# A change to a kernel

A Trainium2 kernel in Tile. Each change is traced through the code before it is run; then its result is given, and at the end why.

## The reference

~~~python
import math
import jax, jax.numpy as jnp
from jax import lax
import numpy as np
D_MODEL = 2048
BATCH = 1
SEQ = 1024
DEPTH = 1
ATT_HEADS = 8
ATT_QK_DIM = 64
ATT_V_DIM = 2 * ATT_QK_DIM
D_ATT = ATT_HEADS * ATT_V_DIM
D_ATT_QK = ATT_HEADS * 2 * ATT_QK_DIM
Q_BLOCK = 128
D_SSM = D_MODEL // 2
SSM_GROUP = 16
SSM_GROUPS = D_SSM // SSM_GROUP
SSM_STATE = 64
DT_MIN = 1e-3
DT_MAX = 1e-1
IN_SIZES = (D_ATT_QK, D_ATT_QK, D_ATT, D_ATT, D_SSM, D_SSM, D_MODEL, D_MODEL)
N_IN = sum(IN_SIZES)
RMS_EPS = 1e-6
kernel_name = "hybrid_diffattn_s5_gated_block"
def rms_norm(x, gain):
    xf = x.astype(jnp.float32)
    y = xf * lax.rsqrt(jnp.mean(xf * xf, axis=-1, keepdims=True) + RMS_EPS)
    return (y * gain.astype(jnp.float32)).astype(x.dtype)
def lambda_init_fn(layer_idx):
    return 0.8 - 0.6 * math.exp(-0.3 * layer_idx)
def diff_attention(q, k, v, lam):
    bsz, seq = q.shape[0], q.shape[1]
    n_blocks = seq // Q_BLOCK
    scale = ATT_QK_DIM ** -0.5
    q_blocks = q.reshape(bsz, n_blocks, Q_BLOCK, ATT_HEADS, 2, ATT_QK_DIM).swapaxes(0, 1)
    k_pos = jnp.arange(seq)
    def one_block(args):
        q_blk, blk = args
        s = jnp.einsum('bqhcd,bkhcd->bhcqk', q_blk, k).astype(jnp.float32) * scale
        q_pos = blk * Q_BLOCK + jnp.arange(Q_BLOCK)
        causal = k_pos[None, :] <= q_pos[:, None]
        s = jnp.where(causal, s, -jnp.inf)
        p = jax.nn.softmax(s, axis=-1)
        w = p[:, :, 0] - lam * p[:, :, 1]
        return jnp.einsum('bhqk,bkhe->bqhe', w.astype(v.dtype), v)
    out = lax.map(one_block, (q_blocks, jnp.arange(n_blocks)))
    return out.swapaxes(0, 1).reshape(bsz, seq, ATT_HEADS, ATT_V_DIM)
def s5_branch(u, lam_re, lam_im, log_dt, b_re, b_im, c_re, c_im, d_skip, w_glu, b_glu):
    f32 = jnp.float32
    bsz, seq, _ = u.shape
    uf = u.astype(f32).reshape(bsz, seq, SSM_GROUPS, SSM_GROUP)
    dt = jnp.exp(log_dt.astype(f32))[:, None]
    lr = lam_re.astype(f32)
    li = lam_im.astype(f32)
    mag = jnp.exp(lr * dt)
    ab_re = mag * jnp.cos(li * dt)
    ab_im = mag * jnp.sin(li * dt)
    nr = ab_re - 1.0
    ni = ab_im
    den = lr * lr + li * li
    coef_re = (nr * lr + ni * li) / den
    coef_im = (ni * lr - nr * li) / den
    br = b_re.astype(f32)
    bi = b_im.astype(f32)
    bb_re = coef_re[..., None] * br - coef_im[..., None] * bi
    bb_im = coef_re[..., None] * bi + coef_im[..., None] * br
    bu_re = jnp.einsum('bsgc,gpc->bsgp', uf, bb_re)
    bu_im = jnp.einsum('bsgc,gpc->bsgp', uf, bb_im)
    a_re = jnp.broadcast_to(ab_re[None, None], (1, seq, SSM_GROUPS, SSM_STATE))
    a_im = jnp.broadcast_to(ab_im[None, None], (1, seq, SSM_GROUPS, SSM_STATE))
    def combine(e1, e2):
        a1r, a1i, b1r, b1i = e1
        a2r, a2i, b2r, b2i = e2
        return (a2r * a1r - a2i * a1i,
                a2r * a1i + a2i * a1r,
                a2r * b1r - a2i * b1i + b2r,
                a2r * b1i + a2i * b1r + b2i)
    _, _, xs_re, xs_im = lax.associative_scan(combine, (a_re, a_im, bu_re, bu_im), axis=1)
    y = (jnp.einsum('bsgp,gcp->bsgc', xs_re, c_re.astype(f32))
         - jnp.einsum('bsgp,gcp->bsgc', xs_im, c_im.astype(f32)))
    y = y.reshape(bsz, seq, D_SSM) + d_skip.astype(f32) * u.astype(f32)
    y = jax.nn.gelu(y.astype(u.dtype))
    return y * jax.nn.sigmoid(y @ w_glu + b_glu)
def setup_inputs(seed: int = 0) -> dict:
    key = jax.random.key(seed)
    ks = jax.random.split(key, 24)
    f32 = jnp.float32
    L = DEPTH
    def nrm(k, shape, std):
        return jax.random.normal(k, shape, f32) * std
    n_idx = jnp.arange(SSM_STATE, dtype=f32)
    lam_re = -0.5 + nrm(ks[10], (L, SSM_GROUPS, SSM_STATE), 0.01)
    lam_im = math.pi * n_idx[None, None, :] + nrm(ks[11], (L, SSM_GROUPS, SSM_STATE), 0.01)
    log_dt = jax.random.uniform(ks[12], (L, SSM_GROUPS), f32,
                                minval=math.log(DT_MIN), maxval=math.log(DT_MAX))
    return {
        "x": jax.random.normal(ks[0], (BATCH, SEQ, D_MODEL), f32),
        "ln_gain": 1.0 + nrm(ks[1], (L, D_MODEL), 0.02),
        "w_in": nrm(ks[2], (L, D_MODEL, N_IN), D_MODEL ** -0.5),
        "q_norm_gain": 1.0 + nrm(ks[3], (L, ATT_QK_DIM), 0.02),
        "k_norm_gain": 1.0 + nrm(ks[4], (L, ATT_QK_DIM), 0.02),
        "lambda_q1": nrm(ks[5], (L, ATT_QK_DIM), 0.1),
        "lambda_k1": nrm(ks[6], (L, ATT_QK_DIM), 0.1),
        "lambda_q2": nrm(ks[7], (L, ATT_QK_DIM), 0.1),
        "lambda_k2": nrm(ks[8], (L, ATT_QK_DIM), 0.1),
        "subln_gain": 1.0 + nrm(ks[9], (L, ATT_V_DIM), 0.02),
        "ssm_lambda_re": lam_re,
        "ssm_lambda_im": lam_im,
        "ssm_log_dt": log_dt,
        "ssm_b_re": nrm(ks[13], (L, SSM_GROUPS, SSM_STATE, SSM_GROUP), (2.0 * SSM_GROUP) ** -0.5),
        "ssm_b_im": nrm(ks[14], (L, SSM_GROUPS, SSM_STATE, SSM_GROUP), (2.0 * SSM_GROUP) ** -0.5),
        "ssm_c_re": nrm(ks[15], (L, SSM_GROUPS, SSM_GROUP, SSM_STATE), (2.0 * SSM_STATE) ** -0.5),
        "ssm_c_im": nrm(ks[16], (L, SSM_GROUPS, SSM_GROUP, SSM_STATE), (2.0 * SSM_STATE) ** -0.5),
        "ssm_d": 1.0 + nrm(ks[17], (L, D_SSM), 0.1),
        "w_glu": nrm(ks[18], (L, D_SSM, D_SSM), D_SSM ** -0.5),
        "b_glu": nrm(ks[19], (L, D_SSM), 0.01),
        "w_proj_att": nrm(ks[20], (L, D_ATT, D_MODEL), D_ATT ** -0.5),
        "w_proj_ssm": nrm(ks[21], (L, D_SSM, D_MODEL), D_SSM ** -0.5),
        "w_out": nrm(ks[22], (L, D_MODEL, D_MODEL), D_MODEL ** -0.5),
    }
def reference(x, ln_gain, w_in, q_norm_gain, k_norm_gain, lambda_q1, lambda_k1, lambda_q2,
              lambda_k2, subln_gain, ssm_lambda_re, ssm_lambda_im, ssm_log_dt, ssm_b_re,
              ssm_b_im, ssm_c_re, ssm_c_im, ssm_d, w_glu, b_glu, w_proj_att, w_proj_ssm, w_out):
    bsz, seq, _ = x.shape
    splits = [int(s) for s in np.cumsum(IN_SIZES)[:-1]]
    for l in range(DEPTH):
        lam_init = lambda_init_fn(l)
        h = rms_norm(x, ln_gain[l])
        proj = h @ w_in[l]
        q, k, v, z_att, u, z_ssm, g_att, g_ssm = jnp.split(proj, splits, axis=-1)
        q = rms_norm(q.reshape(bsz, seq, ATT_HEADS, 2, ATT_QK_DIM), q_norm_gain[l])
        k = rms_norm(k.reshape(bsz, seq, ATT_HEADS, 2, ATT_QK_DIM), k_norm_gain[l])
        v = v.reshape(bsz, seq, ATT_HEADS, ATT_V_DIM)
        lam = (jnp.exp(jnp.sum(lambda_q1[l].astype(jnp.float32) * lambda_k1[l].astype(jnp.float32)))
               - jnp.exp(jnp.sum(lambda_q2[l].astype(jnp.float32) * lambda_k2[l].astype(jnp.float32)))
               + lam_init)
        attn = diff_attention(q, k, v, lam)
        attn = rms_norm(attn, subln_gain[l]) * (1.0 - lam_init)
        y_att = attn.reshape(bsz, seq, D_ATT) * jax.nn.silu(z_att)
        y_ssm = s5_branch(u, ssm_lambda_re[l], ssm_lambda_im[l], ssm_log_dt[l], ssm_b_re[l],
                          ssm_b_im[l], ssm_c_re[l], ssm_c_im[l], ssm_d[l], w_glu[l], b_glu[l])
        y_ssm = y_ssm.astype(x.dtype) * jax.nn.silu(z_ssm)
        merged = (jax.nn.sigmoid(g_att) * (y_att @ w_proj_att[l])
                  + jax.nn.sigmoid(g_ssm) * (y_ssm @ w_proj_ssm[l]))
        x = x + merged @ w_out[l]
    return x
_drawn_inputs = setup_inputs
def setup_inputs(seed=0):
    import zlib
    import numpy as np
    out = dict(_drawn_inputs(seed))
    spreads = {}
    factors = {'ln_gain': 4.846,
     'q_norm_gain': 8.0,
     'k_norm_gain': 8.0,
     'lambda_q1': 200.0,
     'lambda_q2': 3.864,
     'lambda_k2': 5.941,
     'subln_gain': 38.651,
     'ssm_lambda_re': 64.0,
     'ssm_lambda_im': 61.696,
     'ssm_log_dt': 62.12,
     'ssm_b_re': 64.0,
     'ssm_b_im': 64.0,
     'ssm_c_re': 64.0,
     'ssm_c_im': 64.0,
     'ssm_d': 4.386,
     'b_glu': 186.821}
    for name, (base, spread) in spreads.items():
        noise = np.random.default_rng([zlib.crc32(name.encode()), seed]).standard_normal(out[name].shape)
        drawn = base * np.exp(spread * noise) if base else spread * noise
        out[name] = __import__('jax').numpy.asarray(drawn.astype(out[name].dtype))
    for name, factor in factors.items():
        out[name] = (out[name] * factor).astype(out[name].dtype)
    return out
~~~

## The kernel

This version passes the check below. Parts that the changes do not touch are left out, as marked.

~~~python
import itertools
import math
from contextlib import ExitStack
import concourse.bass as bass
import concourse.tile as tile
from concourse import mybir
from concourse._compat import with_exitstack
from concourse.masks import make_identity
F32 = mybir.dt.float32
F32R = mybir.dt.float32r
I32 = mybir.dt.int32
AF = mybir.ActivationFunctionType
ALU = mybir.AluOpType
AX = mybir.AxisListType
PSUM = bass.MemoryType.PSUM
DRAM = bass.MemoryType.DRAM
P = 128
S = 1024
DM = 2048
H = 8
KT = DM // P
NT = S // P
G = 64
CH = 16
NST = 64
TC = 8
NPAIR = G // 2
NP = 1
WT = 512
TAIL = 3
FILL = (10, 9, 10, 9, 10, 9, 10, 9)
KINDS = (("q", 0, 4), ("k", 4, 8), ("v", 8, 12), ("za", 12, 16), ("u", 16, 20), ("zs", 20, 24),
         ("ga", 24, 32), ("gs", 32, 40))
ORDER = (4, 0, 5, 1, 6, 2, 7, 3)
LAG_T = 3.1
LAG_V = 4.5
LAG_S = 0.6
EPS = 1e-6
PACE = 27
WARM = 56
LAM_INIT = 0.8 - 0.6 * math.exp(-0.3 * 0)
NEG = -1.0e30
C_LNG = 0
C_GQ = C_LNG + KT
C_GK = C_GQ + 1
C_SUB = C_GK + 1
C_BGLU = C_SUB + 1
C_LRE = C_BGLU + 8
C_LIM = C_LRE + NPAIR
C_LDT = C_LIM + NPAIR
C_D = C_LDT + NPAIR
N_SMALL = C_D + NPAIR
@with_exitstack
def hybrid_block(ctx: ExitStack, tc: tile.TileContext, x_t, x_n, w_t, w_v, w_glu, w_pa, w_ps,
                 w_out, small, lams, ssm_bc, out):
    nc = tc.nc
    V, A, Q, T, D = nc.vector, nc.scalar, nc.gpsimd, nc.tensor, nc.sync
    def after(ins, other):
        tc.add_manual_dep(ins.ins, other.ins.name,
                          mybir.DependencyInfo(mybir.DependencyClass.Sync, mybir.DependencyReason.DATA),
                          reason="order of loads")
    const = ctx.enter_context(tc.tile_pool(name="const", bufs=1))
    dram = ctx.enter_context(tc.tile_pool(name="dram", bufs=1, space=DRAM))
    wps = []
    def w_s(n, k):
        return w_v[n - 8, k] if 8 <= n < 12 else w_t[n - 4 * (n >= 12), k]
    def split(hi, lo, src, eng=None):
        A.activation(hi, src, AF.Copy)
        (eng or V).tensor_tensor(lo, src, hi.bitcast(F32), ALU.subtract)
    def load_w(src, n, eng=None, pool=None):
        pool, bufs = (wps[0], 2) if pool is None else (pool, 4)
        raw = pool.tile([P, n, WT // n], F32, name="w_raw", tag="w_raw", bufs=bufs)
        D.dma_start(raw, src)
        hi = pool.tile([P, n, WT // n], F32R, name="w_hi", tag="w_hi")
        lo = pool.tile([P, n, WT // n], F32R, name="w_lo", tag="w_lo")
        split(hi, lo, raw, eng)
        return hi, lo
    def newton_rsqrt(pool, y, v, n):
        s = pool.tile(list(v.shape), F32, name=n + "_s", tag=n + "_s", bufs=1)
        yi = y.bitcast(I32)
        V.tensor_scalar(yi, v.bitcast(I32), 1, None, ALU.arith_shift_right)
        V.tensor_scalar(yi, yi, -1.0, float(0x5F3759DF), ALU.mult, ALU.add)
        for _ in range(4):
            V.tensor_tensor(s, y, y, ALU.mult)
            V.tensor_tensor(s, s, v, ALU.mult)
            V.tensor_scalar(s, s, -0.5, 1.5, ALU.mult, ALU.add)
            V.tensor_tensor(y, y, s, ALU.mult)
    def exact_exp(pool, out_, x, n):
        sh = list(x.shape)
        xc = pool.tile(sh, F32, name=n + "xc")
        kf = pool.tile(sh, F32, name=n + "kf")
        r = pool.tile(sh, F32, name=n + "r")
        p = pool.tile(sh, F32, name=n + "p")
        ki = pool.tile(sh, I32, name=n + "ki")
# ... lines 95 to 110 left out
    def exact_sincos(pool, sn, cs, th, n):
        sh = list(th.shape)
        def new(m):
            return pool.tile(sh, F32, name=n + m)
# ... lines 115 to 155 left out
    def cmul(eng, ore, oim, are, aim, bre, bim, t1, t2):
        eng.tensor_tensor(t1, are, bre, ALU.mult)
        eng.tensor_tensor(t2, aim, bim, ALU.mult)
        eng.tensor_tensor(ore, t1, t2, ALU.subtract)
        eng.tensor_tensor(t1, are, bim, ALU.mult)
        eng.tensor_tensor(t2, aim, bre, ALU.mult)
        eng.tensor_tensor(oim, t1, t2, ALU.add)
    sm = const.tile([P, N_SMALL], F32, name="sm")
    ident = const.tile([P, P], F32, name="ident")
    idr = const.tile([P, P], F32R, name="idr")
    maskr = const.tile([P, P], F32R, name="maskr")
    ones2 = const.tile([P, 2], F32, name="ones2")
    sel = const.tile([P, 160], F32R, name="sel")
    gqk = const.tile([P, 1], F32, name="gqk")
    sub8 = const.tile([P, 1], F32, name="sub8")
    nlam = const.tile([P, 1], F32, name="nlam")
    rstd = const.tile([P, NT], F32, name="rstd")
    pad = const.tile([P, 16], F32, name="pad")
    V.memset(pad, 0.0)
    d_k = dram.tile([H, P, S], F32, name="d_k")
    d_qs = [dram.tile([H, P, S], F32, name=f"d_q{i}") for i in range(2)]
    d_ks = [dram.tile([H, P, S], F32, name=f"d_k{i}") for i in range(2)]
    d_vs = [dram.tile([H, P, S], F32, name=f"d_v{i}") for i in range(2)]
    d_x = dram.tile([8, P, S], F32, name="d_x")
    d_u = dram.tile([8, P, S], F32, name="d_u")
    d_p = dram.tile([40, 4, P, 512], F32, name="d_p")
    d_za = dram.tile([H, P, S], F32, name="d_za")
    d_zs = dram.tile([8, P, S], F32, name="d_zs")
    d_ga = dram.tile([KT, P, S], F32, name="d_ga")
    d_gs = dram.tile([KT, P, S], F32, name="d_gs")
    d_yg = dram.tile([8, P, S], F32, name="d_yg")
    d_ys = [dram.tile([8, P, S], F32, name=f"d_ys{i}") for i in range(2)]
    d_ps = dram.tile([KT, P, S], F32, name="d_ps")
    d_o = dram.tile([H, P, S], F32, name="d_o")
    d_row = dram.tile([1, S], F32, name="d_row")
    d_rk = dram.tile([16, S], F32, name="d_rk")
    d_f = dram.tile([H, S], F32, name="d_f")
    d_kz = dram.tile([NPAIR, 32, 256], F32, name="d_kz")
# ... lines 194 to 199 left out
    with tc.tile_pool(name="mk", bufs=1) as mk:
        maskt = mk.tile([P, P], F32, name="maskt")
# ... lines 202 to 209 left out
    def act_half(pool, loader):
        ah = [pool.tile([P, 512], F32R, name="ah", tag=f"ah{k}") for k in range(8)]
        al = [pool.tile([P, 512], F32R, name="al", tag=f"al{k}") for k in range(8)]
        for k in range(8):
            loader(k, ah[k], al[k])
        return ah, al
    def run(steps):
        for _ in steps:
            pass
    def proj_steps(src, a, ps, eng=None, pool=None):
        ah, al = a
        for k in range(8):
            if k % 4 == 0:
                wh, wl = load_w(src[:, k:k + 4], 4, eng, pool)
            for n, (w, b) in enumerate(((wh, ah), (wh, al), (wl, ah))):
                yield T.matmul(ps, lhsT=w[:, k % 4], rhs=b[k], start=(k == 0 and n == 0),
                               stop=(k == 7 and n == 2))
    def bank(pool, tag="pc"):
        return lambda: pool.tile([P, 512], F32, name="pc", tag=tag)
    def ps_tile(t, ct, a, psum, blocks):
        tk = slice(t * 512, (t + 1) * 512)
        ps = psum()
        z = ev.tile([P, 512], F32, name="z", tag="z")
# ... lines 233 to 245 left out
    def branch_weights():
        def blocks():
            for n in range(2 * KT):
                for b in range(2):
                    yield load_w(w_ps[n % KT, :, 4 * b:4 * b + 4], 4, Q if n < 2 * KT - TAIL else V)
        it = blocks()
        queue = [next(it)]
        def take():
            queue.append(next(it, None))
            return queue.pop(0)
        return take
    def finished(src, t):
        def ld(k, hi, lo):
            for d_, s_ in zip((hi, lo), src):
                D.dma_start(d_.bitcast(F32), s_[k, :, t * 512:(t + 1) * 512])
        return ld
    A11, S2, S1, S3, A12, A22, S4 = range(7)
    act = ctx.enter_context(tc.tile_pool(name="act", bufs=1, side="right"))
    with ExitStack() as pa_ctx:
        wp = pa_ctx.enter_context(tc.tile_pool(name="wp", bufs=1, side="right"))
        post = pa_ctx.enter_context(tc.tile_pool(name="post", bufs=1, side="right"))
        hp_ctx = ExitStack()
        hpool = hp_ctx.enter_context(tc.tile_pool(name="hpool", bufs=1))
        acc = pa_ctx.enter_context(tc.tile_pool(name="acc", bufs=4, space=PSUM))
        sps_ctx = ExitStack()
        sps = sps_ctx.enter_context(tc.tile_pool(name="sps", bufs=1, space=PSUM))
        def pair_steps(src, w):
            blocks = []
            for i in range(4):
                raw = wp.tile([P, 512], F32, name="w_raw", tag="w_raw", bufs=5)
# ... lines 276 to 278 left out
            def value(x, y):
                t = wp.tile([P, 512], F32, name="value", tag="value", bufs=2)
                V.tensor_tensor(t, x, y, ALU.add)
                return t
            def parts(i, t):
                hi = wp.tile([P, 512], F32R, name="w_hi", tag=f"w_hi{i}")
                lo = wp.tile([P, 512], F32R, name="w_lo", tag=f"w_lo{i}")
                split(hi, lo, t)
                w[i] = (hi, lo)
# ... lines 288 to 304 left out
        def load_pair(src):
            w = {}
            run(pair_steps(src, w))
            return w
        def prepare(rows):
            for j in range(4):
                a21, a22 = rows[j][:, 512:1024], rows[4 + j][:, 512:1024]
                V.tensor_tensor(a21, a21, a22, ALU.subtract)
        def set_steps(rows, a, steps):
            hs, ls = a
            one, two = slice(0, 512), slice(512, 1024)
            def parts(i, j, x, g=None):
                pool, t = (act, 4 * i + j) if i < 2 else (hpool, f"{i}{j}")
                hi, lo = (pool.tile([P, 512], F32R, name=n, tag=f"{n}{t}") for n in ("ah", "al"))
                hs[i][j], ls[i][j] = hi, lo
                if g is None:
                    split(hi, lo, x)
                else:
                    A.activation(hi, x, AF.Copy, scale=g)
                    V.scalar_tensor_tensor(lo, x, g, hi.bitcast(F32), ALU.mult, ALU.subtract)
# ... lines 325 to 348 left out
        def new_set():
            return [None] * 7, [None] * 7
        def build_set(rows, steps):
            a = new_set()
            run(set_steps(rows, a, steps))
            return a
        def plain_blocks(rows, gain):
            blocks = {}
            for tag, k, t in ((S3, 0, 0), (A12, 0, 1), (A22, 4, 0), (S4, 4, 1)):
                for j in range(k, k + 4):
                    c = slice(t * 512, (t + 1) * 512)
                    D.dma_start(rows[j][:, c], x_t[:, j, c])
                    m = f"{tag}{j % 4}"
                    hi, lo = (hpool.tile([P, 512], F32R, name=y, tag=f"{y}{m}") for y in ("ah", "al"))
                    A.activation(hi, rows[j][:, c], AF.Copy, scale=gain(j))
                    V.scalar_tensor_tensor(lo, rows[j][:, c], gain(j), hi.bitcast(F32), ALU.mult, ALU.subtract)
                    blocks[k // 4, t, j % 4] = hi, lo
                yield blocks
        def plain_pair(n, steps):
            src = w_s(n, 0)
            def weights(i):
                raw = wp.tile([P, 512], F32, name="w_raw", tag="w_raw", bufs=5)
                D.dma_start(raw, src[:, i])
                hi, lo = (wp.tile([P, 512], F32R, name=x, tag=f"{x}{3 + i}") for x in ("w_hi", "w_lo"))
                split(hi, lo, raw)
                return hi, lo
# ... lines 375 to 377 left out
            ps = {o: acc.tile([P, 512], F32, name="acc", tag="acc") for o in ((0, 0), (1, 0), (0, 1), (1, 1))}
            for k, t in ((0, 0), (0, 1), (1, 0), (1, 1)):
# ... lines 380 to 382 left out
                for c in range(2):
                    if t == 0 and c == 1:
                        w[k, 1] = weights(at[k, 1])
                    for j in range(4):
                        hi, lo = blocks[k, t, j]
                        wh, wl = (x[:, j * P:(j + 1) * P] for x in w[k, c])
                        for m, (x, y) in enumerate(((wh, hi), (wh, lo), (wl, hi))):
                            T.matmul(ps[c, t], lhsT=x, rhs=y, start=(k == 0 and j == 0 and m == 0),
                                     stop=(k == 1 and j == 3 and m == 2), skip_group_check=True)
                    if k == 1:
                        st = post.tile([P, 512], F32, name="ps", tag="p1", bufs=2)
                        A.activation(st, ps[c, t], AF.Copy)
                        D.dma_start(d_p[n, out[c, t]], st)
        def gain(k):
            return sm[:, C_LNG + k:C_LNG + k + 1]
        def products(ps, i, a, w, start):
            hs, ls = a
            wh, wl = w[i]
            for j in range(4):
                c = slice(j * P, (j + 1) * P)
                for n, (x, y) in enumerate(((wh, hs), (wh, ls), (wl, hs))):
                    T.matmul(ps, lhsT=x[:, c], rhs=y[i][j], start=(start and j == 0 and n == 0),
                             stop=(j == 3 and n == 2), skip_group_check=True)
        pending = []
        def finish():
            if pending:
                pending.pop()()
        def pair(w, a, out11, out21, out22, out12):
            def bank():
                return acc.tile([P, 512], F32, name="acc", tag="acc")
            pa = bank()
            products(pa, A11, a, w, True)
            p1 = post.tile([P, 512], F32, name="p1", tag="p1", bufs=2)
            A.activation(p1, pa, AF.Copy)
            pb = bank()
            products(pb, S2, a, w, True)
            u2 = post.tile([P, 512], F32, name="u2", tag="u2", bufs=2)
            A.activation(u2, pb, AF.Copy)
# ... lines 421 to 423 left out
            pc = bank()
            products(pc, S1, a, w, True)
            V.tensor_tensor(pc, pc, p1, ALU.subtract)
            products(pb, S3, a, w, False)
            u3 = post.tile([P, 512], F32, name="u3", tag="u3")
            A.activation(u3, pb, AF.Copy)
            out22(pc, u3)
            def rest():
                products(pb, A22, a, w, False)
                out21(pb, p1)
                products(pc, S4, a, w, False)
                out12(pc, u2)
            pending.append(rest)
        def part(n, a, k, w=None):
            def copied(ps):
                st = post.tile([P, 512], F32, name="ps", tag="u3")
                A.activation(st, ps, AF.Copy)
                D.dma_start(d_p[n, 0], st)
            def done(i, op):
                def f(ps, u):
                    V.tensor_tensor(u, ps, u, op)
                    D.dma_start(d_p[n, i], u)
                return f
            pair(w or load_pair(w_s(n, k)), a, copied, done(1, ALU.add), done(2, ALU.subtract),
                 done(3, ALU.subtract))
        def whole(n, a, k, done, qp, rbc=None, w=None):
            at = ((0, 0), (0, 1), (1, 1), (1, 0))
            qs = {}
            if rbc is None:
                for i in range(4):
                    qs[i] = qp.tile([P, 512], F32, name="q", tag="q")
                    D.dma_start(qs[i], d_p[n, i])
            def other(i):
                if i not in qs:
                    c = i // 2
                    q = qp.tile([P, S], F32, name="q", tag="xr", bufs=8)
                    for t in range(2):
                        m = 2 * c + (t if c == 0 else 1 - t)
                        qs[m] = q[:, t * 512:(t + 1) * 512]
                        D.dma_start(qs[m], d_p[n, m])
                    V.tensor_tensor(q, q, rbc, ALU.mult)
                return qs[i]
            e = Q if rbc is None else V
            def first(ps):
                q = other(0)
                V.tensor_tensor(q, ps, q, ALU.add)
                done(*at[0], q)
            def second(ps, u):
                e.tensor_tensor(u, u, other(1), ALU.add)
                V.tensor_tensor(u, ps, u, ALU.add)
                done(*at[1], u)
            def taken(i):
                def f(ps, u):
                    e.tensor_tensor(u, u, other(i), ALU.subtract)
                    V.tensor_tensor(u, ps, u, ALU.subtract)
                    done(*at[i], u)
                return f
            pair(w or load_pair(w_s(n, k)), a, first, second, taken(2), taken(3))
        U = range(16, 20)
        rb_ctx = ExitStack()
        rbc = rb_ctx.enter_context(tc.tile_pool(name="rbp", bufs=1, side="right")).tile([P, S], F32, name="rbc")
        xp = rb_ctx.enter_context(tc.tile_pool(name="xp", bufs=1, side="right"))
        def row(pool=xp):
            return pool.tile([P, S], F32, name="xr", tag="xr", bufs=8)
        warm = sps.tile([P, P], F32, name="warm", tag="v")
# ... lines 489 to 492 left out
        def keep():
            for b in steps:
                blocks.append(b)
                yield b
        plain_pair(16, keep())
        blocks = blocks[0]
        s2 = const.tile([P, 2, NT], F32, name="s2")
        ss = const.tile([P, NT], F32, name="ss")
# ... lines 501 to 509 left out
        rt = sps.tile([NT, P], F32, name="rt", tag="tr", bufs=2)
        T.transpose(rt, rstd, ident)
        rts = const.tile([NT, P], F32, name="rts")
# ... lines 513 to 515 left out
        def normed(k):
            x = row()
            D.dma_start(x, x_t[:, k])
            V.scalar_tensor_tensor(x, x, gain(k), rbc, ALU.mult, ALU.mult)
            return x
# ... lines 521 to 529 left out
        def to_dram(dst):
            def f(n):
                def done(c, t, st):
                    D.dma_start(dst[2 * n + c, :, t * 512:(t + 1) * 512], st)
                return done
            return f
# ... lines 536 to 543 left out
        par = ssm_ctx.enter_context(tc.tile_pool(name="par", bufs=1, side="right"))
        pw = par.tile([P, 2, NPAIR, 9], F32, name="pw")
        coef = par.tile([P, 2, NPAIR], F32, name="coef")
        r8 = par.tile([P, NPAIR], F32, name="r8")
        elo = par.tile([P, 2, NPAIR, 16], F32, name="elo")
        ehi = par.tile([P, 2, NPAIR, 8], F32, name="ehi")
        idc = par.tile([32, CH], F32, name="idc")
        bd = par.tile([P, NP, 2, 32], F32, name="bd")
        sst = par.tile([P, 2, P], F32, name="sst")
        def params():
            with tc.tile_pool(name="pro2", bufs=1, side="right") as pro:
                params_(pro)
        def params_(pro):
            lm = pro.tile([P, 4, 64], F32, name="lm")
            D.dma_start(lm, lams.to_broadcast([P, 4, 64]))
            lp = pro.tile([P, 2, 64], F32, name="lp")
            V.tensor_tensor(lp, lm[:, 0:2], lm[:, 2:4], ALU.mult)
            ls = pro.tile([P, 2], F32, name="ls")
            V.tensor_reduce(ls, lp, AX.X, ALU.add)
            le = pro.tile([P, 2], F32, name="le")
# ... lines 564 to 566 left out
            def new(n):
                return pro.tile([P, NPAIR], F32, name=n)
# ... lines 569 to 581 left out
            pt1 = pro.tile([P, NPAIR, 8], F32, name="pt1")
            pt2 = pro.tile([P, NPAIR, 8], F32, name="pt2")
# ... lines 584 to 631 left out
            zz = pro.tile([P, 1, P], F32, name="zz")
# ... lines 633 to 636 left out
        sp = ssm_ctx.enter_context(tc.tile_pool(name="sp", bufs=1, side="right"))
        ssm = {}
        def ssm_step(i):
            ct, q = divmod(i, 4)
            if q == 0:
                ut = sp.tile([P, S], F32, name="ut", tag="b2")
                D.dma_start(ut, d_u[ct])
                unat = sp.tile([P, 8, TC, CH], F32, name="unat", tag="b1")
                utv = ut.rearrange("p (c j) -> p j c", j=TC)
                for b in range(2):
                    tp = sps.tile([P, 4, P], F32, name="tp", tag="tr", bufs=2)
# ... lines 648 to 652 left out
                ssm["ynat"] = sp.tile([P, TC, 8, CH], F32, name="ynat", tag="b2")
# ... lines 654 to 657 left out
            yt = sp.tile([P, P, TC], F32, name="yt", tag="b1")
            for b in range(2):
                tp = sps.tile([P, 4, P], F32, name="tp", tag="tr", bufs=2)
# ... lines 661 to 664 left out
        def ssm_unit(ct, q, unat, ynat):
            p0 = ct * 4 + q
            pr = slice(p0, p0 + NP)
            tp = sps.tile([P, 2, P], F32, name="tp", tag="tr", bufs=2)
            for g in range(2):
                T.transpose(tp[:, g], unat[:, 2 * q + g].rearrange("p j c -> p (j c)"), ident)
            u = sp.tile([P, 2, P], F32, name="u", bufs=2)
            A.activation(u, tp, AF.Copy)
            bc = sp.tile([P, NP, 4, CH], F32, name="bc", bufs=2)
            D.dma_start(bc, ssm_bc[:, pr])
            bb = sp.tile([P, 2, NP, CH], F32, name="bb", bufs=2)
            s1 = sp.tile([P, NP, 9, CH], F32, name="s1", bufs=2)
            s2 = sp.tile([P, NP, 9, CH], F32, name="s2", bufs=2)
            cf = [coef[:, i, pr].unsqueeze(2).to_broadcast([P, NP, CH]) for i in range(2)]
            cmul(Q, bb[:, 0], bb[:, 1], bc[:, :, 0], bc[:, :, 1], cf[0], cf[1], s1[:, :, 0], s2[:, :, 0])
            bp = sp.tile([P, 2, NP, TC, CH], F32, name="bp", tag="bp", bufs=2)
# ... lines 681 to 683 left out
            ca = sp.tile([P, 2, NP, 9, CH], F32, name="ca", bufs=2)
# ... lines 685 to 693 left out
            cm = sp.tile([P, 2, P], F32, name="cm", bufs=2)
# ... lines 695 to 701 left out
            tp = sps.tile([P, NP, 2, 2, 64], F32, name="tp", tag="tr", bufs=2)
# ... lines 703 to 705 left out
            bm = sp.tile([P, 2, P], F32, name="bm", bufs=2)
            A.activation(bm, tp.rearrange("p r g i n -> p (r g) (i n)"), AF.Copy)
            gp = sps.tile([32, NP, P], F32, name="gp", tag="v")
# ... lines 709 to 712 left out
            gs = sp.tile([32, NP, P], F32, name="gs", tag="f1", bufs=2)
# ... lines 714 to 718 left out
            kr = sp.tile([P, 2, P], F32, name="kr", tag="bp", bufs=2)
# ... lines 720 to 723 left out
            vp = sps.tile([P, NP, 2, P], F32, name="vp", tag="v")
            for g in range(2):
                T.matmul(vp[:, g // 2, g % 2], lhsT=bm[:, g], rhs=u[:, g], start=True, stop=True)
            vs = sp.tile([P, 2, NP, P], F32, name="vs")
# ... lines 728 to 732 left out
            ex = sp.tile([P, 2, NP, 8, 16], F32, name="ex", bufs=2)
            eh = [ehi[:, i, pr].unsqueeze(3).to_broadcast([P, NP, 8, 16]) for i in range(2)]
            el = [elo[:, i, pr].unsqueeze(2).to_broadcast([P, NP, 8, 16]) for i in range(2)]
            e1 = sp.tile([P, NP, 8, 16], F32, name="e1", tag="s1", bufs=2)
            e2 = sp.tile([P, NP, 8, 16], F32, name="e2", tag="s2", bufs=2)
# ... lines 738 to 740 left out
            f1 = sp.tile([P, NP, P], F32, name="f1", tag="f1", bufs=2)
            f2 = sp.tile([P, NP, P], F32, name="f2")
            ro = sp.tile([P, 2, NP, P], F32, name="ro", tag="ro", bufs=2)
# ... lines 744 to 764 left out
            yp = sps.tile([P, NP, 256], F32, name="yp", tag="y")
# ... lines 766 to 773 left out
            w1 = sp.tile([P, 256], F32, name="w1", tag="ro", bufs=2)
# ... lines 775 to 783 left out
        for i, (_, n) in enumerate(order):
            part(n, a, 1)
            while units < min(NPAIR, (i + 1) * NPAIR / PACE):
                ssm_step(units)
                units += 1
                if units == NPAIR:
                    ssm_ctx.close()
                    xp_ctx = ExitStack()
                    xp = xp_ctx.enter_context(tc.tile_pool(name="xp2", bufs=1, side="right"))
                    rows = [row(xp) for _ in range(8)]
                    for k in range(8):
                        D.dma_start(rows[k], d_x[k])
# ... lines 796 to 799 left out
        xp_ctx.close()
        ev_ctx = ExitStack()
        stg = ev_ctx.enter_context(tc.tile_pool(name="stg", bufs=2, side="right"))
        qp = ev_ctx.enter_context(tc.tile_pool(name="qp", bufs=8, side="right"))
        rq = const.tile([P, 16, NT], F32, name="rq")
        nrq = const.tile([P, 16, NT], F32, name="nrq")
        nps = [sps.tile([P, 512], F32, name=f"nps{t}", tag=("v", "y")[t]) for t in range(2)]
        n_norms = [0, 0]
        def qk_norms():
            for t in range(2):
                v = stg.tile([32, 512], F32, name="nv", tag="sq")
                y = stg.tile([32, 512], F32, name="ny", tag="ny", bufs=1)
                V.tensor_scalar(v, nps[t][0:32], 1.0 / 64, EPS, ALU.mult, ALU.add)
                newton_rsqrt(stg, y, v, "nr")
                D.dma_start(d_rk[:, t * 512:(t + 1) * 512], y[16:32])
                yield
                tp = sps.tile([P, 4, 32], F32, name="rqp", tag="tr", bufs=2)
                for j in range(4):
                    T.transpose(tp[:, j], y[:, j * P:(j + 1) * P], ident[0:32, 0:32])
                V.tensor_copy(rq[:, :, 4 * t:4 * t + 4].rearrange("p a t -> p t a"), tp[:, :, 0:16])
            V.tensor_scalar(nrq, rq, -1.0, None, ALU.mult)
        def norms(src, row, t):
            sq = stg.tile([P, 512], F32, name="sq", tag="sq")
            A.activation(sq, src, AF.Square)
            hi, lo = split_tiles()
            split(hi, lo, sq)
            for n, m in enumerate((hi, lo)):
                T.matmul(nps[t], lhsT=sel[:, 32 - row:160 - row], rhs=m,
                         start=(n_norms[t] == 0), stop=(n_norms[t] == 31), skip_group_check=True)
                n_norms[t] += 1
        def store2(dst, hi, lo):
            for d_, s_ in zip(dst, (hi, lo)):
                D.dma_start(d_, s_.bitcast(F32))
        def split_tiles():
            return (stg.tile([P, 512], F32R, name="sh_", tag="sh_"),
                    stg.tile([P, 512], F32R, name="sl_", tag="sl_", bufs=1))
        def evac_q(h, t, st):
            tk = slice(t * 512, (t + 1) * 512)
            hi, lo = split_tiles()
            A.activation(hi, st, AF.Copy, scale=gqk)
            V.scalar_tensor_tensor(lo, st, gqk, hi.bitcast(F32), ALU.mult, ALU.subtract)
            store2([d[h, :, tk] for d in d_qs], hi, lo)
            norms(st, 2 * h, t)
        def evac_k(h, t, st):
            D.dma_start(d_k[h, :, t * 512:(t + 1) * 512], st)
            norms(st, 16 + 2 * h, t)
        def norms_k():
            def load(n):
                h, t = divmod(n, 2)
                st = stg.tile([P, 512], F32, name="ks", tag="ks", bufs=1)
                D.dma_start(st, d_k[h, :, t * 512:(t + 1) * 512])
                rb = stg.tile([P, 512], F32, name="rb", tag="rb", bufs=1)
                for c in range(2):
                    D.dma_start(rb[64 * c:64 * c + 64],
                                d_rk[2 * h + c:2 * h + c + 1, t * 512:(t + 1) * 512].to_broadcast([64, 512]))
                return st, rb
            ahead = load(0)
            for n in range(16):
                yield
                h, t = divmod(n, 2)
                st, rb = ahead
                V.tensor_tensor(st, st, rb, ALU.mult)
                hi, lo = split_tiles()
                split(hi, lo, st)
                store2([d[h, :, t * 512:(t + 1) * 512] for d in d_ks], hi, lo)
                if n < 15:
                    ahead = load(n + 1)
        def evac_v(h, t, st):
            tp = sps.tile([P, 512], F32, name="vt", tag="tr", bufs=2)
            for j in range(4):
                T.transpose(tp[:, j * P:(j + 1) * P], st[:, j * P:(j + 1) * P], ident)
            hi, lo = split_tiles()
            split(hi, lo, tp)
            store2([d[h, :, t * 512:(t + 1) * 512] for d in d_vs], hi, lo)
        def evac_gate(dst, silu):
            def f(i, t, st):
                if silu:
                    sg = stg.tile([P, 512], F32, name="sg", tag="sq")
                    A.activation(sg, st, AF.Sigmoid)
                    Q.tensor_tensor(st, st, sg, ALU.mult)
                else:
                    A.activation(st, st, AF.Sigmoid)
                D.dma_start(dst[i, :, t * 512:(t + 1) * 512], st)
            return f
        evacs = {"q": evac_q, "k": evac_k, "v": evac_v, "za": evac_gate(d_za, True), "zs": evac_gate(d_zs, True),
                 "ga": evac_gate(d_ga, False), "gs": evac_gate(d_gs, False)}
        first = {kind: i for kind, i, _ in KINDS}
        for i, (kind, n) in enumerate(order):
            f, m = evacs[kind], n - first[kind]
            whole(n, a, 0, lambda c, t, st, f=f, m=m: f(2 * m + c, t, st), qp, None, w)
            w = None
            if n == 8:
                steps = qk_norms()
            if n in (8, 10, 12):
                next(steps, None)
            if i == 12:
                ks = norms_k()
            if i >= 12:
                next(ks, None)
        finish()
        ev_ctx.close()
# ... lines 901 to 903 left out
        def head_steps(h):
            n = itertools.count()
            def load(dst, src):
                ins = D.dma_start(dst.bitcast(F32), src)
                i = next(n)
                if h:
                    after(ins, marks[(h - 1) * NT + 1 + i // 2])
            qs, kh, kl, vs = tiles = [], [], [], []
            for c in range(2):
                rows = slice(64 * c, 64 * c + 64)
                q_, k1, k2 = (kq.tile([P, S], F32R, name=n, tag=f"{n}{c}") for n in ("qs", "kh", "kl"))
                for e in range(2):
                    for x, d_ in ((q_, d_qs[e]), (k1, d_ks[0]), (k2, d_ks[1])):
                        load(x[64 * e:64 * e + 64], d_[h, rows])
                        yield tiles
                qs.append(q_)
                kh.append(k1)
                kl.append(k2)
            for n_, d_ in zip(("vh", "vl"), d_vs):
                vs.append(kq.tile([P, NT, P], F32R, name=n_, tag=n_))
                load(vs[-1], d_[h].rearrange("p (t c) -> p t c", c=P))
                yield tiles
        def load_head(h):
            return list(head_steps(h))[-1]
        wps.append(ctx.enter_context(tc.tile_pool(name="wpool", bufs=3)))
        ev = ctx.enter_context(tc.tile_pool(name="ev", bufs=2))
        kq_ctx = ctx.enter_context(ExitStack())
        kq = kq_ctx.enter_context(tc.tile_pool(name="kq", bufs=2))
        gl_ctx = ExitStack()
        gl = gl_ctx.enter_context(tc.tile_pool(name="gl", bufs=3))
        heads = {}
        def first_head():
            for heads[0] in head_steps(0):
                yield
        head0 = first_head()
        def yg_inputs(t):
            def ld(k, hi, lo):
                r = wp.tile([P, 512], F32, name="ya", tag="value", bufs=2)
                D.dma_start(r, d_yg[k, :, t * 512:(t + 1) * 512])
                split(hi, lo, r)
            return ld
        for t in range(2):
            tk = slice(t * 512, (t + 1) * 512)
            ya = act_half(act, yg_inputs(t))
            for ct in range(8):
# ... lines 949 to 951 left out
                for b in range(2):
                    raw = wp.tile([P, 4, P], F32, name="w_raw", tag="w_raw", bufs=5)
                    D.dma_start(raw, w_glu[ct, :, 4 * b:4 * b + 4])
                    m = (2 * ct + b) % 7
                    hi, lo = (wp.tile([P, 4, P], F32R, name=n, tag=f"{n}{m}") for n in ("w_hi", "w_lo"))
                    split(hi, lo, raw)
                    ws.append((hi, lo))
                r = gl.tile([P, 512], F32, name="r", tag="r")
                D.dma_start(r, d_yg[ct, :, tk])
                z = gl.tile([P, 512], F32, name="z", tag="z")
                D.dma_start(z, d_zs[ct, :, tk])
                Q.tensor_tensor(r, r, z, ALU.mult)
                ps = acc.tile([P, 512], F32, name="pg", tag="acc")
# ... lines 965 to 968 left out
                sg = gl.tile([P, 512], F32, name="sg", tag="sg", bufs=2)
                A.activation(sg, ps, AF.Sigmoid, bias=sm[:, C_BGLU + ct:C_BGLU + ct + 1])
                V.tensor_tensor(r, r, sg, ALU.mult)
                hi, lo = (gl.tile([P, 512], F32R, name=n, tag=n, bufs=2) for n in ("yh", "yl"))
# ... lines 973 to 979 left out
    ac2 = ctx.enter_context(tc.tile_pool(name="ac2", bufs=1, space=PSUM, side="right"))
    sums = const.tile([P, H, NT, 2], F32, name="sums")
    ssq = const.tile([P, H, NT], F32, name="ssq")
    with ExitStack() as at:
        at.enter_context(kq_ctx.pop_all())
        pex = at.enter_context(tc.tile_pool(name="pex", bufs=2))
        wtp = at.enter_context(tc.tile_pool(name="wtp", bufs=1))
        osp = at.enter_context(tc.tile_pool(name="osp", bufs=2))
        tiny = at.enter_context(tc.tile_pool(name="tiny", bufs=6))
        ssp = at.enter_context(tc.tile_pool(name="ssp", bufs=2, space=PSUM))
        tps = at.enter_context(tc.tile_pool(name="tps", bufs=1, space=PSUM))
        def weights(i, h, tt, ld):
            qs, kh, kl, _ = ld
            w = (tt + 1) * P
            pc = [pex.tile([P, S], F32, name="pe", tag=f"pe{c}", bufs=4 if c == 0 else 2) for c in range(2)]
            su = tiny.tile([P, 2], F32, name="su", tag="su")
            mx = tiny.tile([P, 2], F32, name="mx", tag="mx")
            if w <= 512:
                both = ssp.tile([P, 2, 512], F32, name="s2", tag="s")
                sc = [both[:, 0], both[:, 1]]
            else:
                sc = [ssp.tile([P, S], F32, name="s", tag="s") for _ in range(2)]
# ... lines 1002 to 1018 left out
            rr = tiny.tile([P, 1], F32, name="rr", tag="rr")
# ... lines 1020 to 1022 left out
        def transpose_w(tt, w, wt):
            t = tt % 4
            for j0 in range(0, tt + 1, 4):
                n = min(4, tt + 1 - j0)
                tp = tps.tile([P, 4, P], F32, name="tp", tag="tp", bufs=2)
                for j in range(n):
                    T.transpose(tp[:, j], w[:, (j0 + j) * P:(j0 + j + 1) * P], ident)
                split(wt[0][:, j0:j0 + n, t * P:(t + 1) * P], wt[1][:, j0:j0 + n, t * P:(t + 1) * P],
                      tp[:, 0:n])
        def values(h, qb, wt, ld):
# ... lines 1033 to 1035 left out
            op = tps.tile([P, 512], F32, name="op", tag="op")
# ... lines 1037 to 1043 left out
            os_ = osp.tile([P, 512], F32, name="os", tag="os")
            A.activation(os_, op, AF.Copy, scale=sub8)
            za = osp.tile([P, 512], F32, name="oz", tag="oz", bufs=1)
            D.dma_start(za, d_za[h, :, tk])
            sq = osp.tile([P, 512], F32, name="osq", tag="osq", bufs=1)
# ... lines 1049 to 1052 left out
        def sums_of(h, qb, sq):
            sm_ = tps.tile([P, 4, 2], F32, name="osm", tag="op")
            for t in range(4):
                T.matmul(sm_[:, t], lhsT=sq[:, t * P:(t + 1) * P], rhs=ones2, start=True, stop=True)
            V.tensor_copy(ssq[:, h, 4 * qb:4 * qb + 4], sm_[:, :, 0])
        late = []
        def put(i, f):
            late.append((i, f))
            late.sort(key=lambda a: a[0])
        def drain(i):
            while late and late[0][0] <= i:
                late.pop(0)[1]()
        def filler():
            psa0 = act_half(act, finished(d_ys, 0))
            for ct in range(KT):
                yield from ps_tile(0, ct, psa0, bank(ac2), ps_weights)
            psa.append(act_half(act, finished(d_ys, 1)))
            for ct in range(KT - TAIL):
                yield from ps_tile(1, ct, psa[0], bank(ssp, "s") if ended and ct % 2 else bank(ac2), ps_weights)
# ... lines 1072 to 1074 left out
        def feed(n):
            owed[0] += n
            while owed[0] > 0:
                owed[0] -= 1
                if next(fill, 0):
                    return
        with tc.manual_schedule(engines={T.engine}):
            for h in range(H):
                ld = heads.get(h) or load_head(h)
                wts = [[wtp.tile([P, 4 * qb + 4, 512], F32R, name=n, tag=f"{n}{qb}") for n in ("wth", "wtl")]
# ... lines 1085 to 1092 left out
                        def vals(i=i, h=h, qb=qb, wt=wts[qb], ld=ld):
                            sq = values(h, qb, wt, ld)
                            put(i + LAG_V + LAG_S, lambda: sums_of(h, qb, sq))
# ... lines 1096 to 1107 left out
        fr = tiny.tile([P, H, NT], F32, name="fr", tag="fr", bufs=1)
# ... lines 1109 to 1114 left out
        fp = tps.tile([64, P], F32, name="fp", tag="tp", bufs=2)
        T.transpose(fp, fr.rearrange("p h t -> p (h t)"), ident)
        fs = tiny.tile([64, P], F32, name="fs", tag="fs", bufs=1)
        V.tensor_copy(fs, fp)
        D.dma_start(d_f.rearrange("h (t p) -> (h t) p", p=P), fs)
    prp = ctx.enter_context(tc.tile_pool(name="prp", bufs=2))
    mg = ctx.enter_context(tc.tile_pool(name="mg", bufs=1))
    po = ctx.enter_context(tc.tile_pool(name="po", bufs=5, space=PSUM))
    ac3 = ctx.enter_context(tc.tile_pool(name="ac3", bufs=2, space=PSUM))
    wp2 = ctx.enter_context(tc.tile_pool(name="wp2", bufs=4))
    def pa_inputs(t, pool):
        tk = slice(t * 512, (t + 1) * 512)
        late = []
        def ld(k, hi, lo):
            r = prp.tile([P, 512], F32, name="pr", tag="pr", bufs=4)
            D.dma_start(r, d_o[k, :, tk])
            f = prp.tile([P, 512], F32, name="pf", tag="pf", bufs=3)
            D.dma_start(f, d_f[k:k + 1, tk].to_broadcast([P, 512]))
            V.tensor_tensor(r, r, f, ALU.mult)
            late.append((hi, lo, r))
            if k:
                split(*late[k - 1])
            if k == 7:
                split(*late[k])
# ... lines 1139 to 1143 left out
    for t in range(2):
        tk = slice(t * 512, (t + 1) * 512)
        mh, ml = [], []
        for ct in range(KT):
            ps = ac3.tile([P, 512], F32, name="pc", tag="pc")
            mark = list(proj_steps(w_pa[ct], halves[t], ps, None, wp2))[0]
            z = ev.tile([P, 512], F32, name="z", tag="z")
            D.dma_start(z, d_ga[ct, :, tk])
            r = prp.tile([P, 512], F32, name="r", tag="r")
# ... lines 1153 to 1155 left out
            mh.append(mg.tile([P, 512], F32R, name="mh", tag=f"mh{ct}"))
            ml.append(mg.tile([P, 512], F32R, name="ml", tag=f"ml{ct}"))
            split(mh[ct], ml[ct], r)
        for cb in range(4):
            ps = [po.tile([P, 512], F32, name="o", tag="o") for _ in range(4)]
# ... lines 1161 to 1167 left out
            for i in range(4):
                tt = slice((4 * t + i) * P, (4 * t + i + 1) * P)
                r = prp.tile([P, 512], F32, name="x", tag="x", bufs=4)
# ... lines 1171 to 1175 left out
    def rep(a):
        return np.concatenate([a, a], axis=0)
# ... lines 1178 to 1182 left out
    def tiles(m):
        k, n = m.shape
        return m.reshape(k // P, P, n // P, P).transpose(2, 1, 0, 3)
    def wide(m):
        k, n = m.shape
        return m.reshape(k // P, P, n // 512, 512).transpose(2, 1, 0, 3)
    def blocks(m):
        k, n = m.shape
        m = m.reshape(k // 1024, 2, 4, P, n // 256, 2, P)[:, :, :, :, :, ::-1]
        return m.transpose(4, 0, 3, 1, 5, 2, 6).reshape(n // 256, k // 1024, P, 4, 512)
# ... lines 1193 to 1198 left out
    def pairs(a):
        a = a.reshape((NPAIR, 2, NST) + a.shape[2:])
        a = np.moveaxis(a, 0, 2)
        return a.reshape((P,) + a.shape[2:])
# ... lines 1203 to 1215 left out
_INS = ["x_t", "x_n", "w_t", "w_v", "w_glu", "w_pa", "w_ps", "w_out", "small", "lams", "ssm_bc"]
def kernel(**inputs):
# ... lines 1218 to 1223 left out
    for name in _INS:
        a = _np.ascontiguousarray(laid[name])
        arrays[f"in_{name}_dram"] = a
        args.append(nc.dram_tensor(f"in_{name}_dram", a.shape, mybir.dt.from_np(a.dtype), kind="ExternalInput").ap())
    args.append(nc.dram_tensor("out_0_dram", (S, DM), F32, kind="ExternalOutput").ap())
# ... lines 1229 to 1233 left out
~~~

## The check

Each version is built for the chip and then run in the instruction-level simulator with its race detector on. The run must end, and the outputs must be finite and agree with the reference within bounds. A version can fail by a data race, a semaphore race, a deadlock, NaN or inf, wrong values, a read of memory that it has not written, or a refusal by the build. The simulator fills memory that was never written with NaN and refuses most reads of bytes that still belong to an earlier tile. Tile gives a tile its slot at its first write; tiles of one tag take their slots in the order in which the code first writes them, while other ready work may be reordered; a deadlock over slots is found when the kernel is built.

## Change 1, to the kernel above

~~~diff
--- before.py
+++ after.py
@@ -395,7 +395,11 @@
                         D.dma_start(d_p[n, out[c, t]], st)
         def gain(k):
             return sm[:, C_LNG + k:C_LNG + k + 1]
+        tick, postponed = [0], []
         def products(ps, i, a, w, start):
+            tick[0] += 1
+            while postponed and postponed[0][0] <= tick[0]:
+                postponed.pop(0)[1]()
             hs, ls = a
             wh, wl = w[i]
             for j in range(4):
@@ -403,7 +407,7 @@
                 for n, (x, y) in enumerate(((wh, hs), (wh, ls), (wl, hs))):
                     T.matmul(ps, lhsT=x[:, c], rhs=y[i][j], start=(start and j == 0 and n == 0),
                              stop=(j == 3 and n == 2), skip_group_check=True)
-        pending = []
+        pending, turn, more = [], [0], []
         def finish():
             if pending:
                 pending.pop()()
@@ -425,7 +429,11 @@
             products(pc, S1, a, w, True)
             V.tensor_tensor(pc, pc, p1, ALU.subtract)
             products(pb, S3, a, w, False)
-            u3 = post.tile([P, 512], F32, name="u3", tag="u3")
+            turn[0] ^= 1
+            if more and turn[0]:
+                u3 = more[0].tile([P, 512], F32, name="u3", tag="u3", bufs=1)
+            else:
+                u3 = post.tile([P, 512], F32, name="u3", tag="u3")
             A.activation(u3, pb, AF.Copy)
             out22(pc, u3)
             def rest():
@@ -800,7 +808,8 @@
         xp_ctx.close()
         ev_ctx = ExitStack()
         stg = ev_ctx.enter_context(tc.tile_pool(name="stg", bufs=2, side="right"))
-        qp = ev_ctx.enter_context(tc.tile_pool(name="qp", bufs=8, side="right"))
+        more.append(stg)
+        qp = ev_ctx.enter_context(tc.tile_pool(name="qp", bufs=5, side="right"))
         rq = const.tile([P, 16, NT], F32, name="rq")
         nrq = const.tile([P, 16, NT], F32, name="nrq")
         nps = [sps.tile([P, 512], F32, name=f"nps{t}", tag=("v", "y")[t]) for t in range(2)]
@@ -808,7 +817,7 @@
         def qk_norms():
             for t in range(2):
                 v = stg.tile([32, 512], F32, name="nv", tag="sq")
-                y = stg.tile([32, 512], F32, name="ny", tag="ny", bufs=1)
+                y = stg.tile([32, 512], F32, name="ny", tag="rb", bufs=1)
                 V.tensor_scalar(v, nps[t][0:32], 1.0 / 64, EPS, ALU.mult, ALU.add)
                 newton_rsqrt(stg, y, v, "nr")
                 D.dma_start(d_rk[:, t * 512:(t + 1) * 512], y[16:32])
@@ -821,12 +830,14 @@
         def norms(src, row, t):
             sq = stg.tile([P, 512], F32, name="sq", tag="sq")
             A.activation(sq, src, AF.Square)
-            hi, lo = split_tiles()
+            hi, lo = (stg.tile([P, 512], F32R, name=n, tag=n) for n in ("nh", "nl"))
             split(hi, lo, sq)
-            for n, m in enumerate((hi, lo)):
-                T.matmul(nps[t], lhsT=sel[:, 32 - row:160 - row], rhs=m,
-                         start=(n_norms[t] == 0), stop=(n_norms[t] == 31), skip_group_check=True)
-                n_norms[t] += 1
+            def add():
+                for m in (hi, lo):
+                    T.matmul(nps[t], lhsT=sel[:, 32 - row:160 - row], rhs=m,
+                             start=(n_norms[t] == 0), stop=(n_norms[t] == 31), skip_group_check=True)
+                    n_norms[t] += 1
+            postponed.append((tick[0] + 3, add))
         def store2(dst, hi, lo):
             for d_, s_ in zip(dst, (hi, lo)):
                 D.dma_start(d_, s_.bitcast(F32))
@@ -888,13 +899,13 @@
             f, m = evacs[kind], n - first[kind]
             whole(n, a, 0, lambda c, t, st, f=f, m=m: f(2 * m + c, t, st), qp, None, w)
             w = None
-            if n == 8:
+            if n == 9:
                 steps = qk_norms()
-            if n in (8, 10, 12):
+            if n in (9, 11, 13):
                 next(steps, None)
-            if i == 12:
+            if i == 20:
                 ks = norms_k()
-            if i >= 12:
+            if i >= 20:
                 next(ks, None)
         finish()
         ev_ctx.close()
~~~

### Trace

1. Hunks in order.
   - `products` gains a counter `tick` and drains the list `postponed` before issuing its own matmuls.
   - `pending, turn, more` are set up.
   - In `pair`, `u3` alternates between `post` and `more[0]` (which becomes `stg`), tag `u3`, `bufs=1`.
   - `more.append(stg)` is added, and `qp` goes from 8 to 5 slots.
   - `y` in `qk_norms` moves from tag `ny` to tag `rb`, which the `[P, 512]` tile `rb` of `norms_k` also uses.
   - `norms` takes `nh`/`nl` tiles of `stg` (2 slots each), and its matmuls into `nps[t]` are postponed to `tick + 3`.
   - The `qk_norms` steps move from n = 8, 10, 12 to n = 9, 11, 13.
   - `norms_k` starts at i = 20 instead of i = 12.

2. Do postponed matmuls all run before `V.tensor_scalar(v, nps[t][0:32], ...)`? A `pair` calls `products` for A11, S2, A12, S1 and S3, and its `rest` adds A22 and S4, which makes 7 ticks. The place of `finish()` inside `pair` is in left-out lines. The norms of n = 7 end with its `out12`, called from `rest` during whole(8) at some tick T. After that, S1 and S3 of whole(8) at least may give T+1 and T+2, and the first `products` of whole(9) gives at least T+3. So the last add is traced before whole(9) returns, and `if n == 9` follows it. This assumes n rises through q, k, v. The building of `order` is left out, but the old trigger at n = 8 needs the same arrangement.

3. Are the flags right? Per t there are 8 q calls and 8 k calls of two matmuls each, so `n_norms[t]` runs 0..31. `start` and `stop` are evaluated when `add` runs, and the list is popped in append order. First trip: count 0 starts the group. Last trip: count 31 stops it. The closure `add` binds `row`, `t`, `hi` and `lo` per call of `norms`, so no late binding occurs. Postponed matmuls land between product groups in other banks (`nps` in `sps`, products in `acc`), so no `first_mm` meets another group's bits. This closes.

4. Can two `nh` slots block? If `finish()` sits after S2, the `out21` norm is due three ticks on, and `out12` and `out11` may follow before it fires. That is three norms for two slots, so the third `A.activation` into `hi` waits for the first norm's matmuls. Those need `sel`, their own hi/lo and PE turns. S1 needs weights and an `acc` bank. The bank is released by Vector reads of earlier outputs, not by the third norm's split. Ready work may pass the blocked write, so no cycle is visible.

5. Does `qp` with 5 slots cycle? `whole` loads four q tiles before `pair`. The previous call still holds `qs[1]` (`second`) and `qs[3]` (`taken(3)`) in `rest`. Six are wanted with five slots, so the last load waits. `second` frees q1 with `e.tensor_tensor(u, u, other(1), ALU.add)`, where u is the old `p1`, and `taken(3)` uses the old `u2`. Neither needs the new weights or new matmuls. The weight loads are other ready work and can pass the waiting load. For q0, `first` needs only `pa`, computed from weights already in hand. No deadlock is found in the printed part.

6. `u3`: with `more` filled, the odd turns use `stg` and the even turns use `post`. Each tile is written by `A.activation(u3, pb, AF.Copy)`, then read and stored by `taken(2)`, so release depends on the evacuation only. `copied` uses `post`'s `u3` only in `part`, before `more` is filled. Closed.

7. Tag `rb`: y for t = 0 is last read by the transposes at n = 11, before y for t = 1 is first written in the same step. y for t = 1 is last read at n = 13. The first `rb` tile comes at i = 20. With u absent from `order` and n rising, i = 20 is n = 24, well after. The slot is sized to the larger tile. Tile orders the reuse.

8. Space: per partition `qp` gives back 3 x 2048 bytes and `ny` gives back 2048. `nh`/`nl` add 4 x 2048 and `u3` adds 2048. Net growth is 2048 bytes, and the total cannot be formed from the printed lines.

9. Does `norms_k` still run to its end? How many entries has `order`? `evacs` has q, k, v, za, zs, ga, gs, and `KINDS` gives them 4+4+4+4+4+8+8 = 36. u has no evacuation, so it cannot be in `order`. Each n is finished once, so i runs 0..35. At i = 20 the generator is made and, in the same trip, `next(ks, None)` runs. Trips 20..35 give 16 calls.

10. Run the generator.
    - Call 1 (i = 20) does `ahead = load(0)`, enters n = 0 and stops at `yield`, with nothing processed.
    - Call 2 (i = 21) processes n = 0, loads 1 and yields at n = 1.
    - Call 9 (i = 28) processes n = 7.
    - Call 16 (i = 35) processes n = 14, loads 15 and stops at the yield of n = 15.

    A seventeenth call is needed to process n = 15. Previously i = 12..35 gave 24 calls, so the generator was exhausted.

11. Does anything else finish it? After the loop come `finish()` and `ev_ctx.close()`. `finish()` only pops the pending `rest` of the last pair. Closing `ev_ctx` ends `stg`, from which `st`, `rb` and the hi/lo tiles come. Lines 901 to 903 are left out, but they stand after that close, so processing n = 15 there would use a closed pool. So `store2([d[h, :, t * 512:(t + 1) * 512] for d in d_ks], hi, lo)` never runs for divmod(15, 2) = (7, 1). Bytes `d_ks[0][7, :, 512:1024]` and `d_ks[1][7, :, 512:1024]` have no other writer in the printed code.

12. Who reads them? `head_steps(7)` loads `k1` and `k2` as `[P, S]` tiles from `d_[h, rows]` with `d_ks[0]` and `d_ks[1]`, all 1024 columns. The copy therefore reads 512 never-written columns of each tensor. The simulator holds NaN there, and for query tiles with w above 512 those keys enter the scores. Masking does not spare them, since the last query tiles see all keys.

13. Remaining place: `d_rk` is written for t = 0 at n = 9 and for t = 1 at n = 11, both before the loads that start at i = 20. No fault here.

14. Weighing: the slot pressure of steps 4 and 5 slows but does not block, and space is a small unproved risk. The missing last trip of `norms_k` is certain on every schedule. It is met when head 7's keys are loaded from scratch DRAM that nothing wrote. The forecast is a read of never-written memory. The same bytes would appear as NaN if only the values were checked.

Verdict before the run: it reads memory that it has not written, or goes out of bounds (chance of passing: 4 in 100).

### Result

The version produced NaN or inf.

~~~text
NonfiniteError: d_k0_75 has 32768 nan elements, 50%
~~~

## Trying a fix

Steps 9 to 12 found this fault. `d_k0_75` is `d_ks[0]`; 32768 is 64 rows by the 512 unwritten columns, 50% of one 64-by-1024 load in `head_steps(7)`. A repair must supply the seventeenth `next(ks, None)`; starting at trip 19 does so inside the loop.

~~~diff
--- before.py
+++ after.py
@@ -904,7 +904,7 @@
             if n in (9, 11, 13):
                 next(steps, None)
-            if i == 20:
+            if i == 19:
                 ks = norms_k()
-            if i >= 20:
+            if i >= 19:
                 next(ks, None)
         finish()
~~~

Trips 19 to 35 give 17 calls: the first loads, the other 16 process n = 0 to 15, so both halves of head 7 reach `d_ks`. Trip 19 is n = 23, after the last use of `y` at n = 13, so tag `rb` stays safe. No pool grows and no slot is added. The remaining risk is a later fault that the NaN hid, or an `order` in the left-out lines that is not 36 long. Chance of passing: 90 in 100.

The patched version passed the check.

The pass confirms that 17 calls exhaust `norms_k`, so the patch cures the fault, for this check; the patched version was not run on a chip. It gives up one trip of the change's later start, 19 instead of 20, and keeps the rest. The forecast's "Trip 19 is n = 23" rests on the left-out building of `order`. One more `next(ks, None)` after the loop and before `ev_ctx.close()` would also supply the seventeenth call, and would keep `i == 20`.

## Why change 1 failed

A Python generator emits only what its calls reach: `norms_k` needs one call to reach its first `yield` and one more for each of its 16 trips. The rule comes from the code. Before the change, `i >= 12` gave 24 calls, more than enough. A chip would be harmed too: half of head 7's keys would be whatever that DRAM held, and later query tiles use them (not run).

The trace in hindsight. The cause was reached, but the outcome was labelled differently: step 14's "The forecast is a read of never-written memory" did not match the result, which was NaN. The same step had noted that these bytes could show as NaN.

Steps 9, 10 and 12 decided it, and they hold.

Steps 2, 7 and 9 rested on the left-out building of `order`, steps 2 and 4 on the unseen place of `finish()`, and step 11 partly on lines 901 to 903. The patched version keeps the postponed matmuls, the five `qp` slots and the new tiles, so its pass settles the doubts of steps 2, 4, 5 and 8 for this check.

To carry over. When a change moves the trip at which a generator starts being stepped, count the calls left against its yields plus the one call that only reaches the first `yield`, and look for anything that exhausts it before its pools close.
